# Two-layer trunk: sparse attention, recurrent mixers, gated per-layer embeddings, final norm

A Trainium2 kernel in Tile, and a series of changes to it. Each change is traced through the code, then its result is given.

Activations lie feature-major in eight chunks of 128 partitions and two token halves (`HALF`), and each is split into a high and a low part so that `mm3` forms a product from three TensorE matmuls. ScalarE and GpSimd split the weights through the `w` staging slots into `wh`/`wl`, `wide`, `wple` or `wheld` tiles, while VectorE and ScalarE evacuate PSUM. `sub_layer_end` projects `Y`, adds the residual, runs the gate loop and then a loop over the two halves, and passes each half with its sum of squares `accs[i]` to `consume`. For the first layer `consume` is `next_layer`, which stores `xd`, fills `X` and refreshes `ncol` and `nrow`; for the second it is `finish_all`, which normalises and stores `out`. Tile derives the semaphores from the order of tile accesses in the code, and pools with a fixed number of slots per tag bound what is live.

## The inputs

The reference program's inputs, by name, type and shape:

~~~text
x: float32 [1, 1024, 1024]
p: float32 [2, 1, 1024, 256]
norm_g: float32 [2, 1024]
final_g: float32 [1024]
ple_w: float32 [2, 256, 1024]
ple_gate_w: float32 [2, 1024, 1024]
t5_table: float32 [32, 16]
attn_w_in: float32 [1, 1024, 3292]
attn_w_out: float32 [1, 1024, 1024]
cmp_pos_k: float32 [1, 32, 64]
cmp_w1_k: float32 [1, 2048, 256]
cmp_w2_k: float32 [1, 256, 64]
cmp_pos_v: float32 [1, 32, 64]
cmp_w1_v: float32 [1, 2048, 256]
cmp_w2_v: float32 [1, 256, 64]
rec_w_in: float32 [1, 1024, 3592]
rec_w_out: float32 [1, 1024, 1024]
lru_conv_w: float32 [1, 4, 512]
lru_conv_b: float32 [1, 512]
lru_wa: float32 [1, 8, 64, 64]
lru_ba: float32 [1, 512]
lru_wx: float32 [1, 8, 64, 64]
lru_bx: float32 [1, 512]
lru_lambda: float32 [1, 512]
mlstm_conv_w: float32 [1, 4, 1024]
mlstm_conv_b: float32 [1, 1024]
mlstm_b_i: float32 [1, 4]
mlstm_b_f: float32 [1, 4]
~~~

## The kernel

This version passes the check below. Parts that the changes do not touch are left out, as marked.

~~~python
import math
from contextlib import ExitStack
import numpy as np
import concourse.bass as bass
import concourse.tile as tile
from concourse import mybir
from concourse._compat import with_exitstack
F32 = mybir.dt.float32
F32R = mybir.dt.float32r
BF = mybir.dt.bfloat16
I32 = mybir.dt.int32
AF = mybir.ActivationFunctionType
OP = mybir.AluOpType
AX = mybir.AxisListType
S = 1024
D = 1024
KT = 8
NT = 8
BIG = 1e30
INF = 3e38
AHEAD, MID = 5, 1
EVAC = 2000
LOAD, PREP = 1, 5
GAP = 6
PRI = 0
LATE_Z = ()
TINY = 1.1754943508222875e-38
EPS = 1e-6
C_ID, C_W, C_CM, C_FORCE, C_ANY, C_TRI, C_LAST, C_MLC, C_END = 0, 128, 512, 640, 768, 769, 897, 1025, 1153
def rd(ap):
    return ap.bitcast(F32)
@with_exitstack
def trunk_kernel(ctx: ExitStack, tc: tile.TileContext, a, out):
    nc = tc.nc
    T, V, A, G = nc.tensor, nc.vector, nc.scalar, nc.gpsimd
    const = ctx.enter_context(tc.tile_pool(name="const", bufs=1))
    wq = nc.gpsimd
    h1 = ctx.enter_context(tc.tile_pool(name="h1", bufs=8))
    dram = ctx.enter_context(tc.tile_pool(name="dram", bufs=1, space=bass.MemoryType.DRAM))
    def wide(pool, shape, dt=F32, name="wide"):
        return pool.tile(list(shape), dt, name=name, tag="wide")
    def tmp(dt=F32, name="tmp", shape=(128, 512)):
        return tmpp.tile(list(shape), dt, name=name, tag="tmp")
    def mm2(name="mm2"):
        return psum.tile([128, 1024], F32, name=name, tag="mm", bufs=2)
    def mm1(name="mm1"):
        return psum.tile([128, 512], F32, name=name, tag="m1", bufs=3)
    def mmn(name):
        return psum.tile([128, 512], F32, name=name, tag="n1", bufs=1)
    scopes = {}
    def enter(name, **kw):
        scopes[name] = ExitStack()
        return scopes[name].enter_context(tc.tile_pool(name=name, reuse_waits="tile", **kw))
    def leave(*names):
        for n in names:
            scopes.pop(n).close()
    l0 = enter("l0", bufs=1)
    psum = enter("ps0", bufs=1, space=bass.MemoryType.PSUM)
    xp = enter("xp", bufs=1)
    rel = enter("rel", bufs=4)
    bigp = enter("big", bufs=7)
    wts, stage = enter("wts", bufs=2), 2
    small = enter("small", bufs=1)
    tmpp = enter("tmp0", bufs=5)
    def big(dt=F32, name="big", shape=(128, 1024)):
        return bigp.tile(list(shape), dt, name=name, tag="big")
    def key(dt=F32R, name="key"):
        return l0.tile([128, 1024], dt, name=name, tag="key", bufs=5)
    cst = const.tile([128, 128], F32, name="cst")
    cst0 = l0.tile([128, C_TRI - C_W], F32, name="cst0")
    ident = cst[:, C_ID:C_ID + 128]
    gn = const.tile([128, 3, KT], F32, name="gn")
    ones = const.tile([128, 1], F32, name="ones")
    V.memset(ones, 1.0)
    zero = const.tile([128, 1], F32, name="zero")
    V.memset(zero, 0.0)
    junkc = const.tile([128, 1], F32, name="junkc")
    lo, hi = slice(0, 64), slice(64, 128)
    def split(h, l, src, eng=V):
        A.activation(h, src, AF.Copy)
        eng.tensor_tensor(l, src, rd(h), op=OP.subtract)
    HALF = (slice(0, 512), slice(512, 1024))
    def square_sum(x, acc):
        sq = tmp(name="sq")
        A.activation(sq, x, AF.Square)
        if acc is None:
            return sq
        V.tensor_tensor(sq, acc, sq, OP.add)
        return sq
    def rstd(acc):
        ps = mmn("ps_ss")
        n = 4
        for t in range(n):
            T.matmul(ps[:, t:t + 1], acc[:, t * 128:(t + 1) * 128], ones, start=True, stop=True)
        v = small.tile([128, 3, n], F32, name="rs", bufs=2)
        V.tensor_scalar(v[:, 0], ps[:, :n], 1.0 / D, EPS, op0=OP.mult, op1=OP.add)
        A.activation(v[:, 1], v[:, 0], AF.Sqrt)
        V.reciprocal(v[:, 1], v[:, 1])
        V.tensor_tensor(v[:, 2], v[:, 1], v[:, 1], OP.mult)
        V.tensor_tensor(v[:, 2], v[:, 2], v[:, 0], OP.mult)
        V.tensor_scalar(v[:, 2], v[:, 2], -0.5, 1.5, op0=OP.mult, op1=OP.add)
        V.tensor_tensor(v[:, 1], v[:, 1], v[:, 2], OP.mult)
        r = mmn("ps_rs")
        for t in range(n):
            T.matmul(r[:, t * 128:(t + 1) * 128], v[:, 1, t:t + 1].to_broadcast([128, 128]), ident,
                     start=True, stop=True)
        return v[:, 1], r
    def halves(pool, name):
        w = [wide(pool, (128, 2, 2, 512), F32R, name) for _ in range(KT // 2)]
        return [(w[k // 2][:, k % 2, 0], w[k // 2][:, k % 2, 1]) for k in range(KT)]
    def scaled(x, g, k, h, l):
        A.activation(h, x, AF.Copy, scale=gn[:, g, k:k + 1])
        V.scalar_tensor_tensor(l, x, gn[:, g, k:k + 1], rd(h), op0=OP.mult, op1=OP.subtract)
    def norms(acc, cols, rows, i):
        c, r = rstd(acc)
        V.tensor_copy(cols[:, i * 4:i * 4 + 4], c)
        A.activation(rows[:, HALF[i]], r, AF.Copy)
    def weights(src, shape, dst=None, space=None):
        a, b = shape
        wh, wl = dst or (wts.tile([128, 1024], F32R, name="wh", tag="wh"),
                         wts.tile([128, 1024], F32R, name="wl", tag="wl"))
        step = max(1, 512 // b)
        for i in range(0, a, step):
            m = min(step, a - i) * b
            w = space or wts.tile([128, 512], F32, name="w", tag="w", bufs=stage)
            wq.dma_start(w[:, :m].rearrange("p (a b) -> p a b", b=b), src[:, i:min(a, i + step)])
            split(wh[:, i * b:i * b + m], wl[:, i * b:i * b + m], w[:, :m], G)
        return [(wh[:, i * b:i * b + b], wl[:, i * b:i * b + b]) for i in range(a)]
    def mm3(ps, wh, wl, xh, xl, first, last):
        T.matmul(ps, wh, xh, start=first, stop=False)
        T.matmul(ps, wh, xl, start=False, stop=False)
        T.matmul(ps, wl, xh, start=False, stop=last)
    def proj(src, X, nk=KT, w=None):
        w = w or weights(src, (nk, 128))
        ps = mm2("ps_proj")
        for c, sl in enumerate(HALF):
            for k in range(nk):
                mm3(ps[:, sl], *w[k], *X[c][k], k == 0, k == nk - 1)
        return ps
    def tokens(X, t, k):
        sl = slice(t % 4 * 128, t % 4 * 128 + 128)
        h, l = X[t // 4][k]
        return h[:, sl], l[:, sl]
    def pair(dt=F32R, n=("kh", "kl")):
        return big(dt, n[0]), big(dt, n[1])
    def times_norm(ps, scale=1.0):
        for sl in HALF:
            t = tmp(name="pn")
            V.scalar_tensor_tensor(t, ps[:, sl], scale, nrow[:, sl], op0=OP.mult, op1=OP.mult)
            yield sl, t
    def stack_q(ps, dst):
        for sl, t in times_norm(ps):
            for e in range(2):
                own, oth = slice(e * 64, e * 64 + 64), slice(64 - e * 64, 128 - e * 64)
                A.activation(dst[e][own, sl], t[own], AF.Copy)
                V.tensor_tensor(dst[e][oth, sl], t[own], rd(dst[e][own, sl]), OP.subtract)
    def stack_k(t, own, kh, kl):
        oth = slice(64 - own.start, 128 - own.start)
        A.activation(kh[own], t[own], AF.Copy)
        A.activation(kh[oth], t[own], AF.Copy)
        V.tensor_tensor(kl[own], t[own], rd(kh[own]), OP.subtract)
        V.tensor_tensor(kl[oth], t[own], rd(kh[own]), OP.subtract)
    def stack_hl(t, own, k):
        oth = slice(64 - own.start, 128 - own.start)
        A.activation(k[own], t[own], AF.Copy)
        V.tensor_tensor(k[oth], t[own], rd(k[own]), OP.subtract)
# ... lines 167 to 169 left out
    wbx = xp.tile([128, 4224], F32R, name="wbx", tag="x")
    wb = []
    ncol = const.tile([128, NT], F32, name="ncol")
    nrow = const.tile([128, S], F32, name="nrow")
    A.activation(ncol[:, :1], zero, AF.Sqrt)
    X = [halves(h1, "x0") for _ in range(2)]
    xin, win = [], []
    def load_x(i, k):
        x = key(F32, "x") if len(xin) < 5 else big(name="x")
        xin.append(x.rearrange("p (a b) -> p a b", a=2))
        nc.sync.dma_start(xin[-1], a["x"][k:k + 2, :, HALF[i]].rearrange("k p s -> p k s"))
    def load_wb(w, n):
        w = w[:, :n * 348].rearrange("p (a b) -> p a b", a=n)
        nc.sync.dma_start(w, a["wb"][:, len(win):len(win) + n, :])
        win.extend(w[:, j] for j in range(n))
    load_x(0, 0)
    for j in range(2):
        load_wb(wts.tile([128, 512], F32, name="w", tag="w", bufs=stage), 1)
    load_x(0, 2)
    load_wb(small.tile([128, 1024], F32, name="wb", tag="bt"), 2)
# ... lines 190 to 195 left out
    for i in range(2):
        for k in range(KT):
# ... lines 198 to 201 left out
            scaled(xin[4 * i + k // 2][:, k % 2], 0, k, *X[i][k])
        acc = None
        for k in range(KT):
            acc = square_sum(xin[4 * i + k // 2][:, k % 2], acc)
        norms(acc, ncol, nrow, i)
    tok = l0.tile([128, NT, 348], F32, name="tok")
    gate, wi = tok[:, :, 320:344], tok[:, :, 344:]
    banks = [m[:, sl] for m in (mm2("ps_tok"), mm2("ps_tok")) for sl in HALF] + [mm1("ps_tok") for _ in range(3)]
    for t in range(NT):
        ps = banks[t] if t < 7 else mm2("ps_tok")
        for k in range(KT):
            mm3(ps[:, :348], *tokens(X, t, k), *wb[k], k == 0, k == KT - 1)
        A.activation(tok[:, t], ps[:, :348], AF.Copy, scale=ncol[:, t:t + 1])
    A.activation(gate, gate, AF.Sigmoid)
    A.activation(junkc, gate[:, NT - 1, :1], AF.Exp)
# ... lines 217 to 227 left out
    xall = xp.tile([128, 4224], F32, name="xall", tag="x")
    mall = l0.tile([128, 4224], BF, name="mall")
    xs, ms = {}, {}
    POOL = ()
    for t in range(2, NT):
# ... lines 233 to 235 left out
        for h in range(4):
            for c in range(0, n, 512):
# ... lines 238 to 243 left out
                r = rel.tile([128, 512], F32, name="relu", tag="relu")
# ... lines 245 to 250 left out
    sm = small.tile([128, 288], F32, name="sm")
# ... lines 252 to 255 left out
    tb = small.tile([96, 16], F32, name="tb")
    tbb = small.tile([97, 16], BF, name="tbb")
    tbp = small.tile([96, 16], BF, name="tbp")
    ohb = small.tile([97, 2, 383], BF, name="ohb", tag="bt")
# ... lines 260 to 266 left out
    bd = dram.tile([16, 128, 385], F32, name="bd")
    bd1 = dram.tile([16, 384], F32, name="bd1")
# ... lines 269 to 276 left out
    biasc = l0.tile([128, 8, 120], F32, name="biasc")
# ... lines 278 to 284 left out
    qd = dram.tile([4, NT, 64, 2, 4, 128], F32, name="qd")
    zd = dram.tile([8, 128, S], F32, name="zd")
    ks, kw = [key(), key()], [key(), key()]
    def keys_of_groups(t, dst, sl):
        stack_hl(t, lo, dst[0][:, sl])
        stack_hl(t, hi, dst[1][:, sl])
    ACT_T = ((2, 7), (2, 5, 7))
    thr = const.tile([128, 2, 6], F32, name="thr")
# ... lines 293 to 295 left out
    cnt = const.tile([128, 6], F32, name="cnt")
    pre = const.tile([128, 6], I32, name="pre")
    cand = const.tile([128, 6], I32, name="cand")
    ncand = const.tile([128, 6], F32, name="ncand")
    keep = const.tile([128, 6], I32, name="keep")
    junk = xp.tile([128, 1024], BF, name="junk")
    junka = xp.tile([128, 1024], mybir.dt.int8, name="junka")
    def count(x, thresh, op, dst):
        V.tensor_scalar(junk[:, :x.shape[1]], x, thresh, None, op0=op, op1=OP.add, accum_out=dst)
    xu = {}
    for t in range(2, NT):
        if t not in ACT_T[0]:
            n = 128 * (t + 1)
            if t == 6 or t == 7 and 6 not in xu:
                xu67 = big(BF, "xu", (128, 2048))
            xu[t] = xu67[:, (t - 6) * 1024:(t - 6) * 1024 + n] if t > 5 else (
                xu[4].tensor if 0 else rel.tile([128, 1024], BF, name="xu", tag="relu")[:, :n])
# ... lines 313 to 327 left out
    kth = const.tile([128, 6], F32, name="kth")
# ... lines 329 to 332 left out
    for t in range(2, NT):
        j = slice(t - 2, t - 1)
        n = 128 * (t + 1)
        w = small.tile([128, 1024], F32, name="tk", tag="bt")
# ... lines 337 to 346 left out
    def store_q(c, q2, t0, n):
        for i in range(2):
            for e in range(2):
                nc.sync.dma_start(qd[c // 2, t0:t0 + n, :, i, (c % 2) * 2 + e, :].rearrange("t d q -> d t q"),
                                  rd(q2[i][e * 64:e * 64 + 64, :n * 128]).rearrange("d (t q) -> d t q", t=n))
# ... lines 352 to 358 left out
    def half_proj(ps, c, i, out):
        w = weights(a["wa"][c], (KT, 128))
        for k in range(KT):
            mm3(ps, *w[k], *X[i][k], k == 0, k == KT - 1)
        V.tensor_tensor(out, ps, nrow[:, HALF[i]], OP.mult)
    def z_store(c, sl, t, g, eng=V):
        A.activation(g, t, AF.Tanh, scale=0.5)
        eng.scalar_tensor_tensor(t, g, 1.0, t, op0=OP.add, op1=OP.mult)
        nc.sync.dma_start(zd[c, :, sl], t)
    def z_gate(c):
        if c in LATE_Z:
            ps, t = mm1("ps_z"), tmp(name="zp")
            half_proj(ps, 15 + c, 0, t)
            z_store(c, HALF[0], t, tmp(name="zg"))
        else:
            ps = proj(a["wa"][15 + c], X)
            with tc.high_priority(offset=EVAC):
                for sl, t in times_norm(ps):
                    z_store(c, sl, t, tmp(name="zg"))
# ... lines 378 to 380 left out
    def blocks_of(w, ps):
        src = []
        for g in range(2):
            own = slice(g * 64, g * 64 + 64)
            k2 = big(name="kc2")
            V.tensor_tensor(k2[lo], ps[own], nrow[own], OP.mult)
            A.activation(k2[hi, :1023], k2[lo, 1:], AF.Copy)
            src.append(k2)
# ... lines 389 to 398 left out
    kcs = l0.tile([128, 128], F32R, name="kcs")
    vc2 = l0.tile([128, 2, 128], F32, name="vc2")
# ... lines 401 to 430 left out
    def first_keys(c, dst):
        ps, t = mm1("ps_kw"), small.tile([128, 512], F32, name="kwp", tag="bt")
        half_proj(ps, c, 0, t)
        keys_of_groups(t, dst, HALF[0])
# ... lines 435 to 444 left out
    def pieces(src, space=None):
        w = []
        for i in (0, 4):
            v = wts.tile([128, 2, 512], F32R, name="wf", tag="wf", bufs=2)
            w += weights(src[:, i:i + 4], (4, 128), (v[:, 0], v[:, 1]), space if i else None)
        return w
    psum = enter("ps1", bufs=1, space=bass.MemoryType.PSUM)
    wm = cst0[:, :384]
    def scores(t, g, h, q, keys, k0, far, near, scale, vi):
        n = 128 * (t + 1) - k0
        nf = max(0, 128 * (t - 1) - k0)
        L = small.tile([128, 1024], F32, name="L", bufs=6)
        st = small.tile([128, 4], F32, name="st", bufs=8)
# ... lines 458 to 460 left out
        for c, m in zip(cut, np.diff(cut).tolist()):
            s = psum.tile([128, 512], F32, name="ps_s", tag="s", bufs=3)
            for i in range(2):
                T.matmul(s[:, :m], q[:, i, h, :], keys[:, k0 + c:k0 + c + m], start=i == 0, stop=i == 1)
            for x, y in ((c, min(nf, c + m)), (max(nf, c), c + m)):
# ... lines 466 to 469 left out
                else:
                    pen, view = near[:, x - nf:y - nf], lambda v: v
                V.tensor_tensor_reduce(view(L[:, x:y]), view(s[:, x - c:y - c]), pen, 1.0, prev, OP.add, OP.min,
                                       st[:, k:k + 1])
# ... lines 474 to 482 left out
    def transposed(L, t, k0):
        nk = t + 1 - k0 // 128
        ps = []
        for b in range(0, nk, 4):
            m = min(4, nk - b)
            pt = psum.tile([128, 512], F32, name="ps_pt", tag="pt", bufs=3)
            for i in range(m):
                T.transpose(pt[:, i * 128:(i + 1) * 128], L[:, (b + i) * 128:(b + i + 1) * 128], ident)
            p = small.tile([128, 512], F32, name="pt", bufs=4)
            A.activation(p[:, :m * 128], pt[:, :m * 128], AF.Copy)
            ps += [p[:, i * 128:(i + 1) * 128] for i in range(m)]
        return ps
    def weighted(ps, O, d, last):
        h, k0, vi = d["h"], d["k0"], d["vi"]
        rows = slice((h % 2) * 64, (h % 2) * 64 + 64)
        c = h // 2 + (2 if vi == 4 else 0)
        cols = slice(c * 128, c * 128 + 128)
        for i, p in enumerate(ps):
            T.matmul(O[rows, cols], tok[:, k0 // 128 + i, vi * 64:vi * 64 + 64], p, start=False, stop=last and i == len(ps) - 1,
                     skip_group_check=True)
    def compressed(g, t, q):
        s = psum.tile([128, 512], F32, name="ps_c", tag="c", bufs=1)
# ... lines 505 to 508 left out
        pc = small.tile([128, 4, 64], F32, name="pc")
        st = small.tile([128, 4, 4], F32, name="stc")
        bc = lambda x: x.unsqueeze(2).to_broadcast([128, 4, 64])
        V.tensor_tensor(pc, s[:, :256].rearrange("p (h c) -> p h c", h=4),
                        biasc[:, g * 4:g * 4 + 4, 56 - 8 * t:120 - 8 * t], OP.add)
# ... lines 514 to 527 left out
        else:
            V.tensor_tensor(pc, pc, bc(st[:, 2]), OP.mult)
            V.scalar_tensor_tensor(pc, pc, TINY, pc, op0=OP.is_ge, op1=OP.mult)
            w = small.tile([128, 160], F32, name="imp")
# ... lines 532 to 541 left out
        pt = psum.tile([128, 512], F32, name="ps_ct", tag="c", bufs=1)
        for i in range(2):
            T.transpose(pt[:, i * 128:(i + 1) * 128], pc[:, 2 * i:2 * i + 2].rearrange("p h c -> p (h c)"), ident)
        p = small.tile([128, 256], F32, name="pct", bufs=1)
# ... lines 546 to 550 left out
    def load(p, t):
        u = Block()
        u.t, u.p, u.q = t, p, {}
        for g in (p, 2 + p):
            u.q[g] = small.tile([128, 2, 4, 128], F32R, name="q", bufs=4)
            for e in range(2):
                nc.sync.dma_start(rd(u.q[g][e * 64:e * 64 + 64]), qd[g, t])
            if g not in bias:
                bias[g] = small.tile([128, 4, 256], F32, name="bias", bufs=4)
                nc.sync.dma_start(bias[g], bass.AP(tensor=bd.tensor, offset=bd.offset + g * 4 * 128 * 385 + 127,
                                                     ap=[[384, 128], [128 * 385, 4], [1, 256]]))
        u.z = small.tile([128, 4, 128], F32, name="z")
# ... lines 563 to 565 left out
    def prepare(u):
# ... lines 567 to 569 left out
        nn = n - nf
        blocks = lambda x: x.rearrange("p (b c) -> p b c", c=64)
        same = lambda v: v
        u.cmp, sel = compressed(g, t, u.q[g])
        k0 = max(0, t - 4) * 128
        w0 = 0 if t >= 4 else 128
        win, chosen, dsa = [], [], []
        for h in range(4):
            mul = lambda b: gate[:, t, (g * 4 + h) * 3 + b:(g * 4 + h) * 3 + b + 1]
            near = bias[g][:, h, 256 - nn:]
            win.append(dict(g=g, h=h, keys=kw[g], k0=k0, near=near, scale=mul(2), vi=2 + g,
                            far=lambda x, y: (wm[:, w0 + x:w0 + y], same)))
            def sel_mask(near=near):
                nm = small.tile([128, 256], F32, name="nm", bufs=3)
                G.tensor_tensor(blocks(nm[:]), blocks(near),
                                sel[:, nf // 64:n // 64].unsqueeze(2).to_broadcast([128, 4, 64]), op=OP.add)
                return nm
            if sel is None:
                more = dict(near=near, far=lambda x, y: (zero.to_broadcast([128, y - x]), same))
            else:
                more = dict(near=sel_mask, far=lambda x, y: (
                    sel[:, x // 64:y // 64].unsqueeze(2).to_broadcast([128, (y - x) // 64, 64]), blocks))
            chosen.append(dict(g=g, h=h, keys=ks[g], k0=0, scale=mul(1), vi=g, **more))
            near = bias[2 + g][:, h, 256 - nn:]
            def top_mask(near=near):
                nm = small.tile([128, 256], F32, name="nm", bufs=3)
                G.tensor_tensor(nm, near, ms[t][:, nf:n], op=OP.add)
                return nm
            dsa.append(dict(g=2 + g, h=h, keys=kb, k0=0, near=top_mask if t >= 2 else near, scale=None, vi=4,
                            far=lambda x, y: (ms[t][:, x:y], same)))
        u.heads = [x for wd in zip(win, dsa) for x in wd] + chosen
        for d in u.heads:
            d["t"], d["q"] = t, u.q[d["g"]]
    def begin(u):
        u.O = psum.tile([128, 512], F32, name="ps_o", tag="o", bufs=1)
        T.matmul(u.O[:, :256], vc2[:, u.p], u.cmp, start=True, stop=False, skip_group_check=True)
    Y = [{}, {}]
    def finish(u):
        c, p = u.t // 4, u.p
        sl = slice(u.t % 4 * 128, u.t % 4 * 128 + 128)
        y = small.tile([128, 4, 128], F32, name="y")
        V.scalar_tensor_tensor(y, u.O.rearrange("p (a b) -> p a b", a=4), 0.5, u.z, op0=OP.mult, op1=OP.mult)
        for i, k in enumerate((2 * p, 4 + 2 * p)):
            if k not in Y[c]:
                Y[c][k] = wide(h1, (128, 2, 2, 512), F32R, "y")
            h, l = Y[c][k][:, :, 0, sl], Y[c][k][:, :, 1, sl]
            A.activation(h, y[:, 2 * i:2 * i + 2], AF.Copy)
            G.tensor_tensor(l, y[:, 2 * i:2 * i + 2], rd(h), op=OP.subtract)
    def attention():
        fw = pieces(a["wa"][6], small.tile([128, 512], F32, name="fill", bufs=1))
# ... lines 620 to 625 left out
        def projections():
            w = fw
            todo = [(kw, 6, 1), (ks, 5, 1)] + [(None, 15 + c, 1) for c in LATE_Z]
            for n, (kind, c, i) in enumerate(todo):
                ps = psum.tile([128, 512], F32, name="ps_fill", tag="pt", bufs=3)
                t = small.tile([128, 512], F32, name="fill", bufs=1)
                for k in range(KT):
                    mm3(ps, *w[k], *X[i][k], k == 0, k == KT - 1)
                    if k < KT - 1:
                        yield
                V.tensor_tensor(t, ps, nrow[:, HALF[i]], OP.mult)
                if kind is None:
                    z_store(c - 15, HALF[i], t, ps, V)
# ... lines 639 to 648 left out
        def mask(j):
            if j < len(units):
                i, k = units[j]
                d = blocks[i].heads[k]
                if callable(d["near"]):
                    d["near"] = d["near"]()
# ... lines 655 to 683 left out
    wq = nc.sync
    first = attention()
    leave("ps1", "att", "l0")
    h2 = ctx.enter_context(tc.tile_pool(name="h2", bufs=8, reuse_waits="tile"))
    Y = [[(Y[c][k // 2 * 2][:, k % 2, 0], Y[c][k // 2 * 2][:, k % 2, 1]) for k in range(KT)] for c in range(2)]
    def sub_layer_end(l, Y, xin, consume, first=None):
        x1 = [halves(h2, "x1") for c in range(2)]
        for c in range(KT):
            ps = proj(a["wo"][l, c], Y, w=first if c == 0 else None)
            for i, sl in enumerate(HALF):
                xr = tmp(name="xr")
                nc.sync.dma_start(xr, xin[c][:, sl])
                V.tensor_tensor(xr, ps[:, sl], xr, OP.add)
                split(*x1[i][c], xr)
        pe = ple.tile([128, 2, 2, 2, 512], F32R, name="pe")
        P = [[(pe[:, c, k, 0], pe[:, c, k, 1]) for k in range(2)] for c in range(2)]
        for k in range(2):
            for c, sl in enumerate(HALF):
                w = tmp(name="p")
                nc.sync.dma_start(w, a["p"][l, k, :, sl])
                split(*P[c][k], w)
        xo = [wide(h1, (128, 2, S), F32, "xo") for _ in range(KT // 2)]
        xo = [xo[c // 2][:, c % 2] for c in range(KT)]
        accs = [None, None]
        def gated(c, i, ps, pp):
            sl = HALF[i]
            x = xo[c][:, sl]
            A.activation(x, ps, AF.Sigmoid)
            V.tensor_tensor(x, pp, x, OP.mult)
            V.tensor_tensor(x, x, rd(x1[i][c][0]), OP.add)
            V.tensor_tensor(x, x, rd(x1[i][c][1]), OP.add)
            accs[i] = square_sum(x, accs[i])
        def embed(pp, w, i):
            for k in range(2):
                mm3(pp, *w[k], *P[i][k], k == 0, k == 1)
        def gate_sum(ps, w, i):
            for k in range(KT):
                mm3(ps, *w[k], *x1[i][k], k == 0, k == KT - 1)
        def embed_weights(c):
            v = ple.tile([128, 2, 256], F32R, name="wple", bufs=2)
            return weights(a["plew"][l, c], (2, 128), (v[:, 0], v[:, 1]))
        held = {}
        def hold(c):
            dst = None
            if c < 6:
                v = wide(h1, (128, 2, 1024), F32R, "wg")
                dst = v[:, 0], v[:, 1]
            v = ple.tile([128, 2, 256], F32R, name="wheld", bufs=4)
            held[c] = weights(a["plew"][l, c], (2, 128), (v[:, 0], v[:, 1])), weights(a["gatew"][l, c], (KT, 128), dst)
        def both_weights(c):
            return embed_weights(c), weights(a["gatew"][l, c], (KT, 128))
        ahead = [both_weights(0)]
        for c in range(4):
            if c < 3:
                ahead.append(both_weights(c + 1))
            if c < 2:
                hold(4 + c)
            we, wg = ahead[c]
            ps = mm2("ps_gate")
            for i, sl in enumerate(HALF):
                pp = mm1("ps_ple")
                embed(pp, we, i)
                gate_sum(ps[:, sl], wg, i)
                gated(c, i, ps[:, sl], pp)
        hold(6)
        hold(7)
        for i in range(2):
            for c in ((4, 5, 6, 7), (6, 7, 4, 5))[i]:
                if c not in held:
                    hold(c)
                t = mm2("ps_gate")
                gate_sum(t[:, :512], held[c][1], i)
                embed(t[:, 512:], held[c][0], i)
                gated(c, i, t[:, :512], t[:, 512:])
            consume(i, xo, accs[i])
    xd = dram.tile([KT, 128, S], F32, name="xd")
    X = []
    def next_layer(i, x, acc):
        X.append(halves(h2, "x1n"))
        for c in range(KT):
            nc.sync.dma_start(xd[c, :, HALF[i]], x[c][:, HALF[i]])
            scaled(x[c][:, HALF[i]], 1, c, *X[i][c])
        norms(acc, ncol, nrow, i)
    wts, stage = enter("wts", bufs=2), 2
    psum = enter("ps2", bufs=1, space=bass.MemoryType.PSUM)
    tmpp = enter("tmp1", bufs=6)
    ple = enter("ple", bufs=1)
    small = enter("small", bufs=2)
    sub_layer_end(0, Y, a["x"], next_layer, first)
    leave("small", "ple", "tmp1", "wfirst")
    l1 = enter("l1", bufs=1)
    tmpp = enter("tmp2", bufs=4)
    small = enter("small", bufs=2)
    vx = l1.tile([128, NT, 4, 129], F32, name="vx")
    G.memset(vx[:, :, :, 128:], 1.0)
    lif = l1.tile([128, NT, 8], F32, name="lif")
    rb = [[], []]
    for grp, k, m in ((0, 0, 3), (0, 3, 3), (0, 6, 2), (1, 0, 4), (1, 4, 4)):
        dst = None
        if grp or k < 6:
            v = wide(h1, (128, 2, 1024), F32R, "rb")
            dst = v[:, 0], v[:, 1]
        rb[grp] += weights(a["rb"][:, k:k + m, 256 * (1 - grp):520 - 264 * grp], (m, 264 - 8 * grp), dst)
    for half in range(2):
        for grp in range(2):
            n = 264 - 8 * grp
            for t in range(half * 4, half * 4 + 4):
                ps = mm1("ps_v")
                for k in range(KT):
                    mm3(ps[:, :n], *tokens(X, t, k), *rb[grp][k], k == 0, k == KT - 1)
                A.activation(vx[:, t, 2 - 2 * grp:4 - 2 * grp, :128], ps[:, :256].rearrange("p (h e) -> p h e", h=2),
                             AF.Copy, scale=ncol[:, t:t + 1])
                if grp == 0:
                    V.tensor_scalar(lif[:, t], ps[:, 256:264], ncol[:, t:t + 1], None, op0=OP.mult)
    cst1 = l1.tile([128, C_END - C_TRI], F32, name="cst1")
    nc.sync.dma_start(cst1, a["cst"][:, C_TRI:])
    vec = l1.tile([128, 3, 4], F32, name="vec")
    nc.sync.dma_start(vec, a["vecs"])
    cw = l1.tile([128, 12, 5], F32, name="cw")
    nc.sync.dma_start(cw[:, :4], a["convc"])
    nc.sync.dma_start(cw[:, 4:], a["convd"])
    bif = l1.tile([128, 8], F32, name="bif")
    nc.sync.dma_start(bif, bass.AP(tensor=a["bif"].tensor, offset=a["bif"].offset, ap=[[0, 128], [1, 8]]))
    def softplus_of_minus(f, w):
        V.tensor_scalar(w[:, 0], f, -1.0, None, op0=OP.mult)
        V.tensor_tensor(w[:, 1], w[:, 0], f, OP.min)
        A.activation(w[:, 1], w[:, 1], AF.Exp)
        V.tensor_scalar(w[:, 2], w[:, 1], 1.0, None, op0=OP.add)
        A.activation(w[:, 3], w[:, 2], AF.Ln)
        V.tensor_scalar(w[:, 2], w[:, 2], -1.0, None, op0=OP.add)
        V.tensor_scalar(w[:, 4], w[:, 2], 0.0, None, op0=OP.is_equal)
        V.tensor_tensor(w[:, 2], w[:, 2], w[:, 4], OP.add)
        V.tensor_tensor(w[:, 3], w[:, 3], w[:, 4], OP.add)
        V.reciprocal(w[:, 2], w[:, 2])
        V.tensor_tensor(w[:, 3], w[:, 3], w[:, 1], OP.mult)
        V.tensor_tensor(w[:, 3], w[:, 3], w[:, 2], OP.mult)
        V.scalar_tensor_tensor(w[:, 0], w[:, 0], 0.0, w[:, 3], op0=OP.max, op1=OP.add)
        return w[:, 0]
    QK = 0.25 * 128 ** -0.5
    N32 = NT * 4
    lf = l1.tile([128, NT, 4], F32, name="lf")
    li = l1.tile([128, NT, 4], F32, name="li")
    bcast = lambda x: x.unsqueeze(1).to_broadcast([128, NT, 4])
    V.tensor_tensor(li, lif[:, :, :4], bcast(bif[:, :4]), OP.add)
    V.tensor_tensor(lf, lif[:, :, 4:], bcast(bif[:, 4:]), OP.add)
    flat = lambda x: x.rearrange("p a b -> p (a b)")
    sp = softplus_of_minus(flat(lf), tmp(name="spf", shape=(128, 5, N32)))
    V.tensor_scalar(flat(lf), sp, -1.0, None, op0=OP.mult)
# ... lines 832 to 841 left out
    bm = l1.tile([128, 2, N32], F32, name="bm")
# ... lines 843 to 851 left out
    lastv = l1.tile([128, 2, N32], F32, name="lastv")
    V.tensor_copy(flat(lastv), ps[:, :2 * N32])
    b_, m_, bl_, ml_ = bm[:, 0], bm[:, 1], lastv[:, 0], lastv[:, 1]
    gt = l1.tile([128, 6, N32], F32, name="gt")
    PREV, U, AS, WK, KEEP, EMN = range(6)
    mp = l1.tile([128, N32], F32, name="mp")
# ... lines 858 to 870 left out
    def rec(dt=F32, name="rec"):
        return rgp.tile([128, 512], dt, name=name, tag="rec", bufs=4)
    def conv(ps, c, half, x):
        w = tmp(name="cin", shape=(128, 515))
        if half:
            V.tensor_tensor(w, ps[:, 509:], nrow[:, 509:], OP.mult)
        else:
            V.memset(w[:, :3], 0.0)
            V.tensor_tensor(w[:, 3:], ps[:, :512], nrow[:, :512], OP.mult)
        A.activation(x, w[:, 3:], AF.Identity, bias=cw[:, c, 4:5], scale=cw[:, c, 3:4])
        for i in range(3):
            V.scalar_tensor_tensor(x, w[:, i:i + 512], cw[:, c, i:i + 1], x, op0=OP.mult, op1=OP.add)
        return x
    s8 = softplus_of_minus(vec[:, 2], l1.tile([128, 5, 4], F32, name="spl"))
    V.tensor_scalar(s8, s8, -8.0, None, op0=OP.mult)
    V.tensor_scalar(vec[:, 1], vec[:, 1], 0.5, None, op0=OP.mult)
    v = rgp.tile([128, 2, 1024], F32R, name="gws")
# ... lines 888 to 925 left out
    C = l1.tile([128, 4, 129], F32, name="C")
    ht = [wide(h1, (128, 2, S), F32, "ht") for _ in range(2)]
    ht = [ht[c // 2][:, c % 2] for c in range(4)]
    for t in range(NT):
        sl = slice(t * 128, (t + 1) * 128)
        col = lambda k, h: gt[:, k, t * 4 + h:t * 4 + h + 1]
        h4 = lambda x: x.rearrange("p (h e) -> p h e", h=4)
        pu = mm1("ps_u")
        for h in range(4):
            T.matmul(pu[:, h * 128:(h + 1) * 128], col(U, h).to_broadcast([128, 128]), ident, start=True, stop=True)
        e = small.tile([128, 512], F32, name="e", tag="e")
# ... lines 937 to 943 left out
        num = small.tile([128, 4, 129], F32, name="num")
# ... lines 945 to 961 left out
        d = small.tile([128, 2, 4], F32, name="den")
        den = num[:, :, 128]
        V.tensor_scalar(d[:, 0], den, -1.0, None, op0=OP.mult)
        V.tensor_tensor(d[:, 0], d[:, 0], den, OP.max)
        V.tensor_tensor(d[:, 0], d[:, 0], gt[:, EMN, t * 4:t * 4 + 4], OP.max)
        V.reciprocal(d[:, 1], d[:, 0])
        V.tensor_tensor(num[:, :, :128], num[:, :, :128], d[:, 1].unsqueeze(2).to_broadcast([128, 4, 128]), OP.mult)
        pt = mm1("ps_ht")
        for h in range(4):
            T.transpose(pt[:, h * 128:(h + 1) * 128], num[:, h, :128], ident)
            A.activation(ht[h][:, sl], pt[:, h * 128:(h + 1) * 128], AF.Copy)
        if t < NT - 1:
            pk = mm1("ps_k")
            for h in range(4):
                T.transpose(pk[:, h * 128:(h + 1) * 128], qk[4 + h][:, sl], ident)
            kw_ = small.tile([128, 512], F32, name="kw", tag="e")
            V.tensor_tensor(h4(kw_[:]), h4(pk[:]), gt[:, WK, t * 4:t * 4 + 4].unsqueeze(2).to_broadcast([128, 4, 128]), OP.mult)
            for p in range(2):
                pc = mm1("ps_C")
                for h in (2 * p, 2 * p + 1):
                    o = pc[:, (h % 2) * 256:(h % 2) * 256 + 129]
                    T.matmul(o, kw_[:, h * 128:(h + 1) * 128], vx[:, t, h], start=True, stop=True)
                    if t:
                        V.scalar_tensor_tensor(C[:, h], C[:, h], col(KEEP, h), o, op0=OP.mult, op1=OP.add)
                    else:
                        V.tensor_copy(C[:, h], o)
    leave("rg")
    tmpp = enter("tmpo", bufs=8)
    Y = [[], []]
    for p in range(4):
        y = hs if p < 2 else ht
        for half in range(2):
            w = wide(h1 if p < 3 else h2, (128, 2, 2, 512), F32R, "y1")
            Y[half] += [(w[:, i, 0], w[:, i, 1]) for i in range(2)]
        for c in (2 * (p % 2), 2 * (p % 2) + 1):
            if p >= 2:
                ps = proj(a["ra"][16 + c], X)
                for sl, g in times_norm(ps):
                    A.activation(g, g, AF.Tanh, scale=0.5)
                    V.scalar_tensor_tensor(y[c][:, sl], g, 1.0, y[c][:, sl], op0=OP.add, op1=OP.mult)
            ps = proj(a["ra"][12 + 8 * (p // 2) + c], X)
            with tc.high_priority(offset=PRI):
                for half, (sl, t) in enumerate(times_norm(ps)):
                    g = tmp(name="zg")
                    A.activation(g, t, AF.Tanh, scale=0.5)
                    V.scalar_tensor_tensor(g, g, 1.0, t, op0=OP.add, op1=OP.mult)
                    V.scalar_tensor_tensor(g, y[c][:, sl], 0.25 if p >= 2 else 0.5, g, op0=OP.mult, op1=OP.mult)
                    split(*Y[half][4 * (p // 2) + c], g)
    leave("tmpo", "small", "tmp2", "l1")
    def finish_all(i, x, acc):
        _, r = rstd(acc)
        for c in range(KT):
            o = x[c][:, HALF[i]]
            V.scalar_tensor_tensor(o, o, gn[:, 2, c:c + 1], r, op0=OP.mult, op1=OP.mult)
            nc.sync.dma_start(out[c][:, HALF[i]], o)
    tmpp = enter("tmp3", bufs=6)
    ple = enter("ple", bufs=1)
    small = enter("small", bufs=2)
    sub_layer_end(1, Y, xd, finish_all)
    leave("small", "ple", "tmp3", "ps2", "wts")
_NAMES = ["x", "p", "gn", "cst", "oh", "sm", "t5", "wa", "wb", "w1", "wo", "plew", "gatew",
          "ra", "rb", "convc", "convd", "gates", "vecs"]
def _constants():
    c = np.zeros((128, C_END), np.float32)
    r = np.arange(128)[:, None]
    j = np.arange(128)[None, :]
    c[:, C_ID:C_ID + 128] = r == j
    c[:, C_W:C_W + 128] = np.where(j > r, 0.0, BIG)
    c[:, C_CM:C_CM + 128] = np.where(j > r, -BIG, 0.0)
    t = np.arange(S).reshape(8, 128).T[:, :, None]
    nb = np.arange(16)[None, None, :]
    cur = t // 64
    forced = (nb == 0) | (nb == cur) | (nb == cur - 1)
    c[:, C_FORCE:C_FORCE + 128] = np.where(nb * 64 <= t, 1e4 * forced, -BIG).reshape(128, 128)
    c[:, C_ANY] = np.arange(128) >= 31
    c[:, C_TRI:C_TRI + 128] = r <= j
    c[:, C_LAST:C_LAST + 128] = r == 127
    c[:, C_MLC:C_MLC + 128] = np.where(r <= j, 0.0, -BIG)
    dist = np.arange(-127, 256)
    n = np.maximum(dist, 0)
    nf = np.maximum(n, 1).astype(np.float32)
    large = 16 + (np.log(nf / np.float32(16)) / np.float32(math.log(128 / 16)) * np.float32(16)).astype(np.int32)
    bucket = np.where(n < 16, n, np.minimum(large, 31))
    oh = np.zeros((97, 383), np.float32)
    for i, d in enumerate(dist):
        oh[[96] if d < 0 else [bucket[i], 32 + bucket[i], 64 + bucket[i]], i] = 1.0
    return c, np.stack([oh, oh[:, ::-1]], 1)
def _layout(i):
    o = {}
    tiles = lambda w: w.reshape(-1, 128, w.shape[-1])
    chunks = lambda w: np.ascontiguousarray(
        w.reshape(w.shape[0] // 128, 128, w.shape[1] // 128, 128).transpose(2, 1, 0, 3))
    vec = lambda v: v.reshape(-1, 128).T
    o["x"] = tiles(i["x"][0].T)
    o["p"] = np.stack([i["p"][l, 0].T.reshape(2, 128, S) for l in range(2)])
    o["gn"] = np.stack([vec(i["norm_g"][0]), vec(i["norm_g"][1]), vec(i["final_g"])], 1)
    o["cst"], o["oh"] = _constants()
    w = i["attn_w_in"][0]
    cols = lambda s, n: w[:, s:s + n]
    o["wa"] = chunks(np.concatenate([cols(2456, 256), cols(2712, 64), cols(2328, 64), cols(512, 256), cols(768, 128),
                                     cols(1024, 128), cols(0, 512), cols(1816, 512), cols(1304, 512),
                                     cols(2780, 512)], 1))
    wb = np.concatenate([cols(896, 128), cols(1152, 128), cols(2392, 64), cols(1280, 24), cols(2776, 4)], 1)
    o["wb"] = tiles(wb).transpose(1, 0, 2)
    o["w1"] = np.stack([i["cmp_w1_k"][0], i["cmp_w1_v"][0]]).reshape(2, 16, 128, 256).transpose(0, 2, 1, 3)
    sm = np.zeros((128, 288), np.float32)
    sm[:, :32] = np.stack([i["cmp_pos_k"][0], i["cmp_pos_v"][0]]).reshape(2, 16, 128).transpose(2, 0, 1).reshape(128, 32)
    sm[:, 32:] = np.stack([i["cmp_w2_k"][0], i["cmp_w2_v"][0]]).reshape(2, 2, 128, 64).transpose(2, 0, 1, 3).reshape(128, 256)
    o["sm"] = sm
    o["t5"] = np.concatenate([np.tile(i["t5_table"], (3, 1)), np.tile(i["t5_table"][31], (96, 1))], 1)
# ... lines 1072 to 1087 left out
def kernel(**inputs):
# ... lines 1089 to 1092 left out
    for name, arr in _layout({k: np.asarray(v) for k, v in inputs.items()}).items():
        arrays[f"in_{name}_dram"] = arr
        aps[name] = nc.dram_tensor(f"in_{name}_dram", arr.shape, mybir.dt.from_np(arr.dtype), kind="ExternalInput").ap()
    out = nc.dram_tensor("out_0_dram", (KT, 128, S), F32, kind="ExternalOutput").ap()
# ... lines 1097 to 1102 left out
~~~

## The check

Each version is built for the chip and then run in the instruction-level simulator with its race detector on. The run must end, and the outputs must be finite and agree with the reference within bounds. A version can fail by a data race (a PSUM bank conflict among them), a semaphore race, a deadlock, NaN or inf, wrong values, a read of memory that it has not written, or a refusal by the build. The simulator fills memory that was never written with NaN and refuses most reads of bytes that still belong to an earlier tile. Tile gives a tile its slot at its first write; tiles of one tag take their slots in the order in which the code first writes them, while other ready work may be reordered; a deadlock over slots is found when the kernel is built.

## Change 1, to the kernel above

~~~diff
--- before.py
+++ after.py
@@ -22,6 +22,7 @@
 EVAC = 2000
 LOAD, PREP = 1, 5
 GAP = 6
+HOLD = {1: 4, 2: 5}
 PRI = 0
 LATE_Z = ()
 TINY = 1.1754943508222875e-38
@@ -736,8 +737,8 @@
         for c in range(4):
             if c < 3:
                 ahead.append(both_weights(c + 1))
-            if c < 2:
-                hold(4 + c)
+            if c in HOLD:
+                hold(HOLD[c])
             we, wg = ahead[c]
             ps = mm2("ps_gate")
             for i, sl in enumerate(HALF):
@@ -745,17 +746,21 @@
                 embed(pp, we, i)
                 gate_sum(ps[:, sl], wg, i)
                 gated(c, i, ps[:, sl], pp)
-        hold(6)
-        hold(7)
+        for c in range(4, 8):
+            if c not in held:
+                hold(c)
+        rest = None
         for i in range(2):
             for c in ((4, 5, 6, 7), (6, 7, 4, 5))[i]:
-                if c not in held:
-                    hold(c)
                 t = mm2("ps_gate")
                 gate_sum(t[:, :512], held[c][1], i)
                 embed(t[:, 512:], held[c][0], i)
                 gated(c, i, t[:, :512], t[:, 512:])
-            consume(i, xo, accs[i])
+                if rest:
+                    rest()
+                    rest = None
+            rest = consume(i, xo, accs[i])
+        return rest
     xd = dram.tile([KT, 128, S], F32, name="xd")
     X = []
     def next_layer(i, x, acc):
@@ -763,13 +768,13 @@
         for c in range(KT):
             nc.sync.dma_start(xd[c, :, HALF[i]], x[c][:, HALF[i]])
             scaled(x[c][:, HALF[i]], 1, c, *X[i][c])
-        norms(acc, ncol, nrow, i)
+        return lambda: norms(acc, ncol, nrow, i)
     wts, stage = enter("wts", bufs=2), 2
     psum = enter("ps2", bufs=1, space=bass.MemoryType.PSUM)
     tmpp = enter("tmp1", bufs=6)
     ple = enter("ple", bufs=1)
     small = enter("small", bufs=2)
-    sub_layer_end(0, Y, a["x"], next_layer, first)
+    sub_layer_end(0, Y, a["x"], next_layer, first)()
     leave("small", "ple", "tmp1", "wfirst")
     l1 = enter("l1", bufs=1)
     tmpp = enter("tmp2", bufs=4)
@@ -1009,6 +1014,8 @@
                     split(*Y[half][4 * (p // 2) + c], g)
     leave("tmpo", "small", "tmp2", "l1")
     def finish_all(i, x, acc):
+        return lambda: finish_half(i, x, acc)
+    def finish_half(i, x, acc):
         _, r = rstd(acc)
         for c in range(KT):
             o = x[c][:, HALF[i]]
@@ -1017,7 +1024,7 @@
     tmpp = enter("tmp3", bufs=6)
     ple = enter("ple", bufs=1)
     small = enter("small", bufs=2)
-    sub_layer_end(1, Y, xd, finish_all)
+    sub_layer_end(1, Y, xd, finish_all)()
     leave("small", "ple", "tmp3", "ps2", "wts")
 _NAMES = ["x", "p", "gn", "cst", "oh", "sm", "t5", "wa", "wb", "w1", "wo", "plew", "gatew",
           "ra", "rb", "convc", "convd", "gates", "vecs"]
~~~

The change moves the `hold` calls, and has `consume` return a closure that `sub_layer_end` calls after the next chunk or hands to its caller. Two things are to be checked: whether the `wh`, `wl`, `wheld` and `wide` slots suffice for the new order of first writes, and whether each half's `acc` stays valid until its one deferred `rstd` reads it.

`HOLD` is `{1: 4, 2: 5}`, so the gate loop calls `hold(4)` at c = 1 and `hold(5)` at c = 2, and `for c in range(4, 8)` adds 6 and 7. That is four `wheld` tiles in `bufs=4`. In `h1` two `wg` tiles join four `xo` tiles, six of eight slots, and the `proj(a["wo"][l, c], Y, ...)` reads that free `Y` are issued earlier. `wh` and `wl` are first written for chunks 0, 1, 2, 3, 6, 7. Each takes the slot of the tile two before it, whose `proj` or `gate_sum` reads already stand earlier in the code. Every slot is met.

`accs[0]` is the `sq` tile of half 0's last chunk. Before `rest()` one more `sq` is written, for chunk 6 of half 1, which adds the old `accs[1]`: three live tiles in six `tmp` slots. `accs[1]` is read by the caller's `()`, ahead of the `leave` that closes `tmp1` or `tmp3`. `i` and `acc` are parameters of the `consume` function, so each closure keeps its own half, and each half's `rstd` runs once.

Verdict: it passes the check.

Result: the version passed the check.

## Change 2, on top of change 1

~~~diff
--- before.py
+++ after.py
@@ -737,8 +737,8 @@
         for c in range(4):
             if c < 3:
                 ahead.append(both_weights(c + 1))
-            if c in HOLD:
-                hold(HOLD[c])
+            if c < 2:
+                hold(4 + c)
             we, wg = ahead[c]
             ps = mm2("ps_gate")
             for i, sl in enumerate(HALF):
~~~

The change issues `hold(4)` and `hold(5)` in the first two passes of the gate loop, in place of the passes that `HOLD` names. Two things are to be checked: whether the `wide` tiles of `h1` that `hold` writes can get slots at that point beside `Y` and `xo`, and whether `held` has all four of its entries, within the `wheld` slots, before the half loop.

With `if c < 2`, pass 0 issues `hold(4)` ahead of `gated(0, ...)` and pass 1 issues `hold(5)`. The first writes under `wide` in `h1` are then the `wg` tile of 4, the `xo` tile of chunks 0 and 1, the `wg` tile of 5, and three further `xo` tiles. That makes six tiles for eight slots. `Y` is last read by the `proj(a["wo"][l, c], Y, ...)` matmuls of c = 7, which the code issues earlier. Their weights also come first under the `w`, `wh` and `wl` tags, so nothing those matmuls wait for stands behind `hold(4)`. The slots come free.

`held` receives 4 and 5 in the gate loop. `for c in range(4, 8)` finds 6 and 7 missing and adds them, so the four entries exist before `held[c][1]` is first indexed. Each call takes one `wheld` tile, four in `bufs=4`, and the second layer opens a new `ple` pool. Chunks 6 and 7 take `wh` and `wl` slots that `gate_sum` of chunks 2 and 3 has already read. The closures are still called through `rest()` and `()`.

Verdict: it passes the check.

Result: the version passed the check.

## Change 3, on top of change 1

~~~diff
--- before.py
+++ after.py
@@ -1024,7 +1024,7 @@
     tmpp = enter("tmp3", bufs=6)
     ple = enter("ple", bufs=1)
     small = enter("small", bufs=2)
-    sub_layer_end(1, Y, xd, finish_all)()
+    sub_layer_end(1, Y, xd, finish_all)
     leave("small", "ple", "tmp3", "ps2", "wts")
 _NAMES = ["x", "p", "gn", "cst", "oh", "sm", "t5", "wa", "wb", "w1", "wo", "plew", "gatew",
           "ra", "rb", "convc", "convd", "gates", "vecs"]
~~~

The change drops the call on the value that the last `sub_layer_end(1, Y, xd, finish_all)` returns. Two things are to be checked: whether `finish_half` runs for both values of `i`, so that `out` is written over `HALF[0]` and `HALF[1]`, and whether the closure called within the half loop reads its `acc` and `xo` while both are valid.

`rest = consume(i, xo, accs[i])` makes one closure per half. The one for i = 0 is called by `rest()` after chunk 6 of half 1, so `finish_half` issues its 8 stores to `out[c][:, HALF[0]]`. The one for i = 1 is made after the last chunk and leaves only through `return rest`. The line `sub_layer_end(1, Y, xd, finish_all)` discards it, and the next line is `leave("small", "ple", "tmp3", "ps2", "wts")`. `finish_half` runs once out of two, and 8 of the 16 stores are never issued.

The closure that does run is sound. Its `acc` shares six `tmp` slots with the old `accs[1]` and one new `sq`, three live tiles. It scales `xo` over columns 0 to 511, while half 1 writes columns 512 to 1023 of the same tiles.

The fault is therefore confined to `HALF[1]`. In all 8 chunks, `out` keeps its NaN fill for tokens 512 to 1023, half of the output, because the `rstd`, the scaling and the DMA for that half do not exist in the built kernel.

Verdict: it produces NaN or inf.

Result: the version produced NaN or inf.

~~~text
output 0 (1, 1024, 1024): relative error nan (under 2e-2 is asked for); farthest at (0, 512, 0): nan for -17.819355010986328; 524288 of 1048576 elements are not finite
~~~
